# A change to a kernel

A Trainium2 kernel in raw Bass. Each change is traced through the code before it is run; then its result is given, and at the end why.

## The inputs

From the reference program:

~~~python
D_MODEL = 1024
BATCH = 1
SEQ = 256
DEPTH = 1
PLE_DIM = 256
D_POOL = 512
POOL_WINDOWS = (2, 4, 8, 16)
N_POOL_GROUPS = len(POOL_WINDOWS)
POOL_GROUP = D_POOL // N_POOL_GROUPS
D_ATTN = D_MODEL - D_POOL
N_HEADS = 8
HEAD_DIM = D_ATTN // N_HEADS
MOBA_BLOCK = 256
MOBA_TOPK = 3
Q_CHUNK = 32
NUM_BUCKETS = 32
MAX_DISTANCE = 128
D_FF = 2816
CONV_WIDTH = 3
EPS = 1e-6
D_IN = D_POOL + 3 * D_ATTN
DEPTH_2 = 2
N_MEM = 256
N_MIXERS = 3
HEAD_DIM_2 = 64
MIX_HEADS = 12
MIX_WIDTH = MIX_HEADS * HEAD_DIM_2
XA_HEADS = 4
XA_WIDTH = XA_HEADS * HEAD_DIM_2
OUT_IN = MIX_WIDTH + XA_WIDTH
ROPE_THETA = 500000.0
ROT_DIM = HEAD_DIM_2 // 4
LN_EPS = 1e-5
RMS_EPS = 1e-6
DEEPNORM_ALPHA = (2.0 * DEPTH_2) ** 0.25
DEEPNORM_BETA = (8.0 * DEPTH_2) ** -0.25
NSA_KV_HEADS = 4
NSA_GROUP = MIX_HEADS // NSA_KV_HEADS
NSA_KV_WIDTH = NSA_KV_HEADS * HEAD_DIM_2
CMP_LEN = 32
CMP_STRIDE = 16
CMP_HIDDEN = 128
SEL_BLOCK = 64
SEL_TOPK = 16
WINDOW = 512
NSA_QBLOCK = 32
MLA_Q_RANK = 256
def setup_inputs(seed=0):
    out = dict(first_inputs(seed))
    for name, value in second_inputs(seed + 1).items():
        if name != "x":
            out[name + "_2"] = value
    return out
def setup_inputs(seed=0):
    import zlib
    import numpy as np
    out = dict(_drawn_inputs(seed))
    spreads = {}
    factors = {'conv_b': 3.584,
     'nsa_cmp_pe_2': 6.227,
     'mla_q_norm_2': 8.0,
     'mla_kv_norm_2': 8.0,
     'moe_b_grp_2': 6.314,
     'moe_b_exp_2': 8.0}
    for name, (base, spread) in spreads.items():
        noise = np.random.default_rng([zlib.crc32(name.encode()), seed]).standard_normal(out[name].shape)
        drawn = base * np.exp(spread * noise) if base else spread * noise
        out[name] = __import__('jax').numpy.asarray(drawn.astype(out[name].dtype))
    for name, factor in factors.items():
        out[name] = (out[name] * factor).astype(out[name].dtype)
    return out
~~~

## The kernel

This version passes the check below. Parts that the changes do not touch are left out, as marked.

~~~python
from contextlib import ExitStack
import numpy as np
import concourse.bass as bass
from concourse import mybir
F32 = mybir.dt.float32
F32R = mybir.dt.float32r
I32 = mybir.dt.int32
ALU = mybir.AluOpType
ACT = mybir.ActivationFunctionType
AX = mybir.AxisListType
T, D = 256, 1024
KC = 8
# ... lines 13 to 28 left out
def constants():
# ... lines 30 to 44 left out
    for g, w in enumerate((2, 4, 8, 16)):
# ... lines 46 to 69 left out
class Banks:
# ... lines 71 to 74 left out
    def plan(self, stage, n, banks, own=True):
# ... lines 76 to 81 left out
    def work(self, stage, n, own=True):
        self.plan(stage, n, [(self.turn + i) % 4 for i in range(4)], own)
        self.turn = (self.turn + n) % 4
# ... lines 85 to 87 left out
    def ap(self, stage, i):
        return self.psum[self.at[stage, i][0]]
# ... lines 90 to 119 left out
def build(nc, ins, out, const, onehot, scratch):
    ctx = ExitStack()
    with ctx:
# ... lines 123 to 132 left out
        s_cast, s_cut, s_pc = sem("s_cast"), sem("s_cut"), sem("s_pc")
# ... lines 134 to 153 left out
        s_msq, s_mnorm, s_mrope, s_qr, s_kp = (sem(f"s_{n}") for n in ("msq", "mnorm", "mrope", "qr", "kp"))
# ... lines 155 to 161 left out
        B = Banks(psum, [sem(f"s_full{i}") for i in range(8)], [sem(f"s_evac{i}") for i in range(8)])
# ... lines 163 to 170 left out
        with ExitStack() as same:
            hTr, yTr = (same.enter_context(nc.sbuf_tensor(n, [128, KC, T], F32R)) for n in ("hTr", "yTr"))
        hT = sb("hT", [128, KC, T])
        yT = sb("yT", [128, KC, T])
# ... lines 175 to 191 left out
        wge = sb("wge", [128, 2, KC, 20])
# ... lines 193 to 210 left out
        memT = ar(KC * T).rearrange("p (c t) -> p c t", c=KC)
# ... lines 212 to 228 left out
        pj = ar(2 * 2600).rearrange("p (t n) -> p t n", t=2)
        qT2 = ar(6 * T).rearrange("p (c t) -> p c t", c=6)
        xqT = ar(2 * T).rearrange("p (c t) -> p c t", c=2)
# ... lines 232 to 248 left out
        xT = ring[:, 2048:4096].rearrange("p (c t) -> p c t", c=KC)
# ... lines 250 to 257 left out
        pm = ar(2 * 672).rearrange("p (t n) -> p t n", t=2)
        cqT = ar(2 * T).rearrange("p (c t) -> p c t", c=2)
        ckT = ar(T).rearrange("p (c t) -> p c t", c=1)
        xqT2 = ar(2 * T).rearrange("p (c t) -> p c t", c=2)
# ... lines 262 to 284 left out
        gmax, gs, m1, m2, rk = (sm(2) for _ in range(5))
# ... lines 286 to 304 left out
        def cols(w, kc, n0, n):
            return (lambda a: a[:, 0:kc * n].rearrange("p (c n) -> p c n", c=kc),
                    w[:, n0:n0 + n].rearrange("(c p) n -> p c n", p=128))
        w_in, w_up, w_down, w_n = ins["w_in"][0], ins["w_up"][0], ins["w_down"][0], ins["nsa_w_in_2"][0]
        w_m, w_kv, w_o2 = ins["mla_w_in_2"][0], ins["mem_w_kv_2"], ins["w_out_2"]
        units, piece, name_of = [], [], {}
        def unit(name, parts, m=0, n=0):
            u = len(units)
            name_of[name] = u
            before = units[u - 3]["parts_so_far"] if u >= 3 else 0
            units.append(dict(parts=parts, parts_so_far=before + len(parts), pieces=(len(piece), len(piece) + n)))
            for j in range(n):
                piece.append((u, j, m))
        def by_cols(name, w, n0, n):
            unit(name, [cols(w, KC, n0, n)], 2 * n, KC // 2)
# ... lines 320 to 322 left out
        def memory_units(i):
            unit(f"mk{i}", [cols(w_kv[i], KC, 0, 256)])
            unit(f"mv{i}", [cols(w_kv[i], KC, 256, 256)])
        first_half = half_k(w_in, 0, 512)
        unit("in0", [half_k(w_in, 1, 512)], 1024, 4)
        for c in range(1, 4):
            by_cols(f"in{c}", w_in, c * 512, 512)
        memory_units(0)
        for c in range(2):
            by_cols(f"out{c}", ins["w_out"][0], c * 512, 512)
        memory_units(1)
        for u in range(NJ // 2):
            unit(f"up{u}", [(lambda a, gv=gv: a[:, 0:4096].rearrange("p (c n) -> p c n", c=8)[:, :, gv * 256:gv * 256 + 256],
                             w_up[:, gv * DFF + u * 256:gv * DFF + u * 256 + 256].rearrange("(c p) n -> p c n", p=128))
                            for gv in range(2)], 1024, 4)
        for u in range(6):
            n = min(4, NJ - 4 * u)
            unit(f"dn{u}", [(lambda a, n=n: a[:, 0:n * 1024].rearrange("p (c n) -> p c n", c=n),
                             w_down[u * 512:u * 512 + n * 128, :].rearrange("(c p) n -> p c n", p=128))], 1024, n)
        unit("ple", [(lambda a: a[:, 0:2048].rearrange("p (c n) -> p c n", c=2),
                      ins["w_ple"][0].rearrange("(c p) n -> p c n", p=128))])
        for c in range(2):
            by_cols(f"pg{c}", ins["w_ple_gate"][0], c * 512, 512)
        for c in (1, 2, 0):
# ... lines 347 to 359 stand in the diff
        unit("ukv", [(lambda a: a[:, 0:1536], ins["mla_w_ukv_2"][0])])
        by_cols("ob1", w_o2[1], 512, 512)
        def slot_of(name):
            return slots[name_of[name] % 3]
        def loaded(name):
            u = name_of[name]
            return s_w[u % 3], 16 * units[u]["parts_so_far"]
        def first_piece(name):
            return units[name_of[name]]["pieces"][0]
        def used(p, c):
            return s_pc, 2 * p + 1 + c
# ... lines 371 to 390 left out
        B.work("h1", 4)
        B.work("u", 2, own=False)
        for stage in ("rows", "rb", "pe"):
            B.side(stage, 1)
        for stage in ("q", "k", "v"):
            B.work(stage, 2, own=False)
# ... lines 397 to 405 left out
        B.work("mix", 4)
        B.work("out", 4, own=False)
        for stage, n in (("mk1", 1), ("h2a", 2), ("mv1", 2), ("h2b", 2)):
            B.work(stage, n)
        B.work("up", NJ, own=False)
        B.work("p", 1)
        B.plan("dn", 4, [4, 5, 6, 7], own=False)
        B.work("ple", 4)
# ... lines 414 to 420 stand in the diff
        attention_tiles(1, 32, 8)
        B.work("oa", 4, own=False)
        def moe_tiles(i):
            for t in range(2):
                B.work(f"xr{i}{t}", 2)
                B.work(f"lg{i}{t}", 1)
            B.work(f"lt{i}", 1)
            B.work(f"ct{i}", 1)
            settled[f"moe{i}"] = list(B.drains)
# ... lines 430 to 437 stand in the diff
            if n >= 2:
                B.work(f"mt{n - 2}", 2)
        for n in (4, 5):
            B.work(f"mt{n}", 2)
        attention_tiles(2, 32, 8)
        B.work("ob", 4, own=False)
        moe_tiles(1)
        def pair_jobs(heads, make, p0=0):
# ... lines 446 to 461 left out
        def nsa(h, t):
# ... lines 463 to 465 left out
            return dict(
                S=[(q, ksT[r:r + 64, kv + 1 - h % 2, 0:w], w, mk),
                   (q, kwT[r:r + 64, kv + 1 - h % 2, 0:w], w, mk)],
                v=[[pj[:, s, 1536 + kv * 64:1536 + kv * 64 + 64] for s in range(2)],
                   [pj[:, s, 2048 + kv * 64:2048 + kv * 64 + 64] for s in range(2)]],
# ... lines 471 to 476 left out
        def cross(i, xq):
            def make(h, t):
                r, c = 64 * (h % 2), h // 2
                return dict(S=[(xq[r:r + 64, c, t * 128:t * 128 + 128], mkT[r:r + 64, i, c, :], 256, None)],
                            v=[[mv[:, i, s, h * 64:h * 64 + 64] for s in range(2)]])
            return make
        attn = [pair_jobs(8, moba), pair_jobs(12, nsa) + pair_jobs(4, cross(0, xqT), 6),
                pair_jobs(12, mla) + pair_jobs(4, cross(1, xqT2), 6)]
        tiles, count = [0], 0
        for jobs in attn:
            for j in jobs:
                j.update(J=count, q0=tiles[-1], todo=[(q, s) for q, sp in enumerate(j["S"]) for s in range(sp[2] // 128)])
                tiles.append(tiles[-1] + len(j["S"]))
# ... lines 490 to 498 left out
        def sync_program(e):
# ... lines 500 to 567 left out
            def expert_loads(i, held, after):
                s = s_m[i]
                for n in range(NHALF):
# ... lines 571 to 576 left out
                    elif n == 11:
                        e.wait_ge(s_pc, 2 * units[name_of[held[2]]]["pieces"][1])
# ... lines 579 to 607 left out
            expert_loads(0, ("n5", "oa0", "oa1"), ("m0", "m1", "ob0"))
# ... lines 609 to 615 left out
        def tensor_program(e):
            def claim(stage, i):
                sem_, n = B.free(stage, i)
                if n:
                    e.wait_ge(sem_, n)
                return B.ap(stage, i)
            def await_empty(*stages):
                for stage in stages:
                    for sem_, n in B.all_empty(stage):
                        e.wait_ge(sem_, n)
            def turn_row(stage, i0, t, src):
                for c in range(2):
                    bk = claim(stage, i0 + c)
# ... lines 629 to 632 left out
            def turn_cols(stage, src, c0, chunks, step=128):
                for c in range(0, chunks, 2):
                    bk = claim(stage, c // 2)
                    m = min(2, chunks - c)
                    for q in range(2 * m):
                        cc = c0 + (c + q // 2) * step
                        ins_ = e.transpose(bk[:, q * 128:q * 128 + 128], src[:, q % 2, cc:cc + 128], ident)
                    ins_.then_inc(B.sem_full(stage, c // 2))
            def memory_weights(name):
                return slot_of(name)[:, 0:KC * 256].rearrange("p (c n) -> p c n", c=KC)
            def mem_k(i):
                e.wait_ge(*loaded(f"mk{i}"))
                wv = memory_weights(f"mk{i}")
                bk = claim(f"mk{i}", 0)
                for q in range(2):
                    for k in range(KC):
                        ins_ = e.matmul(bk[:, q * 256:q * 256 + 256], wv[:, k, q * 128:q * 128 + 128], memT[:, k, :],
                                        start=(k == 0), stop=(k == KC - 1))
                ins_.then_inc(B.sem_full(f"mk{i}", 0))
            def mem_v(i):
                e.wait_ge(*loaded(f"mv{i}"))
                wv = memory_weights(f"mv{i}")
                for t in range(2):
                    bk = claim(f"mv{i}", t)
                    for k in range(KC):
                        ins_ = e.matmul(bk[:, 0:256], memT[:, k, t * 128:t * 128 + 128], wv[:, k, :],
                                        start=(k == 0), stop=(k == KC - 1))
                    ins_.then_inc(B.sem_full(f"mv{i}", t))
            def memory_beside(i, step):
                if step == 0:
                    claim("kv0", i)
                    e.wait_ge(*loaded("mv0" if i else "mk0"))
                q, k0 = step // 2, 4 * (step % 2)
                for k in range(k0, k0 + 4):
# ... lines 667 to 670 left out
                    ins_ = e.matmul(B.ap("kv0", i)[:, q * 256:q * 256 + 256], l, r, start=(k == 0), stop=(k == KC - 1))
                if step == 3:
                    ins_.then_inc(B.sem_full("kv0", i))
            def three(o, l, r, first, last, group=False):
                for i, (a, b) in enumerate(((0, 0), (0, 1), (1, 0))):
                    ins_ = e.matmul(o, l[a], r[b], start=first and i == 0, stop=last and i == 2, skip_group_check=group)
                return ins_
            def cut(p):
                e.wait_ge(s_cut, p + 1)
                return [a[:, 0:piece[p][2]] for a in pieces[p % 4]]
            def tok3_steps(bks, pair, n, p0, steps, each=2):
                for j in steps:
                    pc = cut(p0 + j)
                    for t in range(2):
                        for q in range(each):
                            c = each * j + q
                            ins_ = three(bks[t][:, 0:n], [a[:, c, t * 128:t * 128 + 128] for a in pair],
                                         [a[:, q * n:q * n + n] for a in pc], c == 0, c == KC - 1)
                        ins_.then_inc(s_pc)
            def two_banks(stage, i0):
                return [claim(stage, i0 + t) for t in range(2)]
            def tok3(stage, i0, pair, n, p0):
                tok3_steps(two_banks(stage, i0), pair, n, p0, range(4))
            def feat3(stage, i0, pair, n, chunk, p0):
                bks = [claim(stage, i0 + c) for c in range(2)]
                for j in range(4):
                    pc = cut(p0 + j)
                    for c in range(2):
                        for h in range(2):
                            for q in range(2):
                                o = q * n + chunk(c, h)
                                ins_ = three(bks[c][:, h * 256:h * 256 + 256], [a[:, o:o + 128] for a in pc],
                                             [a[:, 2 * j + q, :] for a in pair], j == 0 and q == 0 and h == 0,
                                             j == 3 and q == 1 and h == 1, True)
                        ins_.then_inc(s_pc)
            def pairs(c, h):
                return (2 * c + h) * 128
            def out_proj(stage, pair, p0):
                tok3(stage, 0, pair, 512, p0)
                bks = [claim(stage, 2 + t) for t in range(2)]
                for t in range(2):
                    for j in range(4):
                        pc = cut(p0 + 4 + j)
                        for q in range(2):
                            ins_ = three(bks[t][:, :], [a[:, 2 * j + q, t * 128:t * 128 + 128] for a in pair],
                                         [a[:, q * 512:q * 512 + 512] for a in pc], j == 0 and q == 0, j == 3 and q == 1)
                        if t == 0 and j == 3 or t == 1 and j == 0:
                            ins_.then_inc(s_pc, 1)
                        elif t == 1:
                            ins_.then_inc(s_pc, 2)
            def attention(a):
# ... lines 722 to 725 left out
                for u in range(n + 4):
# ... lines 727 to 740 left out
                    if 3 <= u <= n + 2:
                        for i in (2 * u - 6, 2 * u - 5):
                            j = jobs[i]
                            bk = claim(f"t{a}", i)
                            e.wait_ge(s_nm, j["J"] + 1)
                            for o, (q, s) in enumerate(j["todo"]):
# ... lines 747 to 753 left out
                    if u >= 4:
                        two = jobs[2 * u - 8:2 * u - 6]
                        t = two[0]["t"]
                        if t == 0:
                            claim(f"o{a}", two[0]["pair"])
                        if a == 1 and u == 4:
                            await_empty("pt")
# ... lines 761 to 763 left out
                        mm = [[(j["v"][q][s], Tr[j["J"] % 4][:, o * 128:o * 128 + 128]) for o, (q, s) in enumerate(j["todo"])]
# ... lines 765 to 772 left out
            for t in range(2):
                e.wait_ge(s_z, t + 1)
                turn_row("h1", 2 * t, t, z)
            await_empty("h1")
            h1 = (hTr, yTr)
            feat3("u", 0, h1, 512, pairs, first_piece("in0"))
            e.wait_ge(s_cst, 16)
            e.wait_ge(s_early, 16 * 14)
            bk = claim("rows", 0)
            e.transpose(bk[:, 0:NROWS], rows[0:NROWS, :], ident[0:NROWS, 0:NROWS]).then_inc(B.sem_full("rows", 0))
            bk = claim("rb", 0)
            e.wait_ge(s_relx, 1)
            e.matmul(bk[0:8, 0:384], relx[0:33, :], oh[0:33, :], start=True, stop=True).then_inc(B.sem_full("rb", 0))
            bk = claim("pe", 0)
            e.transpose(bk[:, 0:32], pes[0:32, :], ident[0:32, 0:32]).then_inc(B.sem_full("pe", 0))
            feat3("q", 0, h1, 512, pairs, first_piece("in1"))
# ... lines 789 to 791 left out
            feat3("k", 0, h1, 512, pairs, first_piece("in2"))
            tok3("v", 0, h1, 512, first_piece("in3"))
            await_empty("memT")
            attention(0)
            e.wait_ge(s_small, 16 * 11)
            for g in range(4):
                bk = claim("mix", g)
                e.wait_ge(s_mix, g + 1)
                e.matmul(bk[:, 0:256], wpool[:, g, :], uT[:, g, :], start=True, stop=True).then_inc(B.sem_full("mix", g))
            await_empty("o0", "mix")
# ... lines 802 to 808 left out
            await_empty("h2a", "h2b")
            for u in range(NJ // 2):
                feat3("up", 2 * u, h1, 512, lambda c, h: h * 256 + c * 128, first_piece(f"up{u}"))
            e.wait_ge(s_p, 16)
            bk = claim("p", 0)
# ... lines 814 to 816 left out
            acc = [claim("dn", o) for o in range(4)]
            p0 = first_piece("dn0")
            def down_rows(j, outs):
                pc = cut(p0 + j)
                e.wait_ge(s_h2, j + 1)
                for o in outs:
                    t, hf = o // 2, o % 2
                    ins_ = three(acc[o][:, :], [a[:, j, t * 128:t * 128 + 128] for a in (h2h, h2l)],
                                 [a[:, hf * 512:hf * 512 + 512] for a in pc], j == 0, j == NJ - 1)
                return ins_
            for j in range(NJ - 4):
                down_rows(j, range(4)).then_inc(s_pc, 2)
            for t in range(2):
                for j in range(NJ - 4, NJ):
                    ins_ = down_rows(j, (2 * t, 2 * t + 1))
                    if t == 0 and j == NJ - 1 or t == 1 and j == NJ - 4:
                        ins_.then_inc(s_pc, 1)
                    elif t == 1:
                        ins_.then_inc(s_pc, 2)
            e.wait_ge(*loaded("ple"))
            await_empty("p")
            wv = slot_of("ple")[:, 0:2048].rearrange("p (c n) -> p c n", c=2)
            for o in range(4):
                t, hf = o // 2, o % 2
                bk = claim("ple", o)
# ... lines 842 to 848 left out
            await_empty("x2")
            out_proj("pg", h1, first_piece("pg0"))
# ... lines 851 to 853 left out
            await_empty("x3")
            tok3("n", 0, h1, 512, first_piece("n1"))
            tok3("n", 2, h1, 512, first_piece("n2"))
            tok3("n", 4, h1, 512, first_piece("n0"))
            for i in range(4):
                e.wait_ge(*B.empty("n", i))
            for kv in range(2):
                for c in range(0, 5, 2):
                    i = 3 * kv + c // 2
                    bk = claim("kc", i)
                    m = min(2, 5 - c)
                    for q in range(2 * m):
                        c0 = 704 + kv * 256 + (c + q // 2) * 64
                        w = 64 if c == 4 else 128
                        ins_ = e.transpose(bk[0:w, q * 128:q * 128 + 128], pj[:, q % 2, c0:c0 + w], ident)
                    ins_.then_inc(B.sem_full("kc", i))
            e.wait_ge(s_rope, 2)
            turn_cols("ks", pj, 1280 - 64, 5, 64)
            def hidden(kv):
                wv = slot_of("cmp")[:, kv * 2048:kv * 2048 + 2048].rearrange("p (c h) -> p c h", c=16)
                bk = claim(f"ch{kv}", 0)
                for c in range(16):
                    ins_ = e.matmul(bk[:, 0:75].rearrange("p (h n) -> p h n", h=5), wv[:, c, :],
                                    kvX[kv][:, :, 2 * c:2 * c + 225:16], start=(c == 0), stop=(c == 15))
                ins_.then_inc(B.sem_full(f"ch{kv}", 0))
            def compressed(kv):
                e.wait_ge(*B.empty(f"ch{kv}", 0))
                bk = claim(f"cc{kv}", 0)
                for h in range(4):
                    ins_ = e.matmul(bk[0:NCMP, h * 64:h * 64 + 64], hid[:, kv, h * 15:h * 15 + 15], w2c[:, kv, :],
# ... lines 884 to 895 stand in the diff
            compressed(0)
            compressed(1)
            bks, p0 = two_banks("n", 8), first_piece("n3")
            tok3_steps(bks, h1, 512, p0, range(2))
            bk = claim("kt", 0)
            e.wait_ge(s_kcr, 1)
            for h in range(5):
                ins_ = e.transpose(bk[:, h * 15:h * 15 + 15], kcp[0:NCMP, h * 64:h * 64 + 128], ident[0:NCMP, 0:NCMP])
            ins_.then_inc(B.sem_full("kt", 0))
            tok3_steps(bks, h1, 512, p0, range(2, 4))
            await_empty("qt", "kt")
            for t in range(2):
                bk = claim("cs", t)
                for c in range(6):
# ... lines 910 to 921 stand in the diff
                for q in range(4):
# ... lines 923 to 929 stand in the diff
            def experts(i):
                s = s_m[i]
                for t in range(2):
                    e.wait_ge(s_x[t], 4 + 2 * i)
                    turn_row(f"xr{i}{t}", 0, t, x)
                    await_empty(f"xr{i}{t}")
                    bk = claim(f"lg{i}{t}", 0)
                    for k in range(KC):
                        ins_ = e.matmul(bk[0:20, 0:128], wge[:, i, k, :], xT[:, k, t * 128:t * 128 + 128],
                                        start=(k == 0), stop=(k == KC - 1))
                    ins_.then_inc(B.sem_full(f"lg{i}{t}", 0))
                await_empty(f"lg{i}0", f"lg{i}1")
                bk = claim(f"lt{i}", 0)
# ... lines 943 to 945 left out
                bk = claim(f"ct{i}", 0)
# ... lines 947 to 954 left out
                for b, d in enumerate(settled[f"moe{i}"]):
# ... lines 956 to 1055 left out
            def many_tokens(i, s):
# ... lines 1057 to 1073 left out
                for ex in range(16):
# ... lines 1075 to 1084 left out
                    for f in range(4):
# ... lines 1086 to 1089 left out
                        for gv in range(2):
                            for c in range(KC):
                                wv = half_view("gu"[gv], p, ee, c // 4)
                                ins_ = e.matmul(bk[:, gv * 256:gv * 256 + 256], wv[:, c % 4, f * 128:f * 128 + 128],
                                                xT[:, c, :], start=(c == 0), stop=(c == KC - 1))
                        ins_.then_inc(s["uf"])
                    if ex:
                        down(ex - 1)
                down(15)
            experts(0)
            e.wait_ge(s_join, 4)
            for t in range(2):
# ... lines 1102 to 1111 stand in the diff
                ins_ = e.transpose(bk[:, q * 128:q * 128 + 128], pm[:, q % 2, (q // 2) * 128:(q // 2) * 128 + 128], ident)
            ins_.then_inc(B.sem_full("cq", 0))
            bk = claim("ck", 0)
            for q in range(2):
                ins_ = e.transpose(bk[:, q * 128:q * 128 + 128], pm[:, q, 256:384], ident)
            ins_.then_inc(B.sem_full("ck", 0))
            wq_ = slot_of("uq")[:, 0:2304].rearrange("p (c n) -> p c n", c=2)
            wk_ = slot_of("ukv")[:, 0:1536]
            def project(n):
                part, kind = n // 2, n % 2
                for t in range(2):
                    bk = claim(f"mp{n}", t)
# ... lines 1124 to 1131 left out
            def turn_heads(n):
# ... lines 1133 to 1136 left out
                else:
                    await_empty(f"mp{n}")
                    e.wait_ge(s_kp, 2 * part + 2)
                for hh in range(2):
                    bk = claim(f"mt{n}", hh)
# ... lines 1142 to 1147 left out
            await_empty("cq", "ck")
# ... lines 1149 to 1155 left out
            await_empty("o2")
            out_proj("ob", (yTr, hTr), first_piece("ob0"))
            experts(1)
        def vector_program(e):
# ... lines 1160 to 1162 left out
            def evac(stage, i, dst, src, scale=None, full=None):
                e.wait_ge(*(full or B.full(stage, i)))
                if scale is None:
                    e.tensor_copy(dst, src).then_inc(B.sem_empty(stage, i))
                else:
                    e.tensor_scalar(dst, src, scale, None, ALU.mult).then_inc(B.sem_empty(stage, i))
# ... lines 1169 to 1175 left out
            def cut(p0, p1):
                for p in range(p0, p1):
                    u, j, m = piece[p]
                    phi, plo = pieces[p % 4]
                    e.wait_ge(s_cast, p + 1)
                    e.tensor_tensor(plo[:, 0:m], slots[u % 3][:, j * m:j * m + m], phi[:, 0:m].bitcast(F32),
                                    ALU.subtract).then_inc(s_cut)
# ... lines 1183 to 1243 left out
            def attention(a, out_dst):
                jobs = attn[a]
                n = len(jobs) // 2
                for u in range(n + 5):
                    if u < n:
                        ms = unit_stats(jobs[2 * u]["J"] // 2)
                        for i in (2 * u, 2 * u + 1):
# ... lines 1251 to 1256 left out
                            for q, (lq, kk, w, mk) in enumerate(j["S"]):
# ... lines 1258 to 1283 left out
                    if a == 0 and 4 <= u <= 7:
                        cut(first_piece("out0") + u - 4, first_piece("out0") + u - 3)
# ... lines 1286 to 1297 left out
            turned_low("h1", 0, 0, (hTr, yTr))
            cut(0, 1)
            turned_low("h1", 2, 1, (hTr, yTr))
            cut(1, 4)
# ... lines 1302 to 1329 left out
            for n, (stage, dst) in enumerate((("u", uT), ("q", qT), ("k", kT))):
                p0 = first_piece(f"in{n}")
                cut(p0 + 4, p0 + 8)
                evac(stage, 1, dst[:, 2:4, :], B.ap(stage, 1)[:, :].rearrange("p (c t) -> p c t", c=2),
                     -0.125 if stage == "q" else None, used(p0 + 3, 1))
# ... lines 1335 to 1348 left out
            evac("v", 1, vt[:, 1, :], B.ap("v", 1)[:, :], None, used(p0 + 3, 1))
# ... lines 1350 to 1355 left out
            cut(p0 + 4, p0 + 8)
            for t in range(2):
                evac("out", t, z[:, t, 0:512], B.ap("out", t)[:, :], None, used(p0 + 3, t))
            for t in range(2):
                evac("out", 2 + t, z[:, t, 512:1024], B.ap("out", 2 + t)[:, :], None, (s_pc, 2 * p0 + (16 if t else 9)))
# ... lines 1361 to 1364 left out
            cut(p0, p0 + 2)
            evac("mv1", 0, mv[:, 1, 0, :], B.ap("mv1", 0)[:, 0:256])
            turned_low("h2b", 0, 1, (hTr, yTr))
            cut(p0 + 2, p0 + 4)
            for u in range(NJ // 2):
                p0 = first_piece(f"up{u}")
                cut(p0 + 4, p0 + 8)
# ... lines 1372 to 1389 left out
            cut(p0 + 4, p0 + NJ)
            for t in range(2):
                for hf in range(2):
                    evac("dn", 2 * t + hf, z[:, t, hf * 512:hf * 512 + 512], B.ap("dn", 2 * t + hf)[:, :], None,
                         (s_pc, 2 * (p0 + NJ - 4) + (8 if t else 1)))
                add_normed(t, 2, 6 + 2 * t)
            p0 = first_piece("pg0")
            cut(p0, p0 + 2)
            for t in range(2):
                turned_low("x2", 2 * t, t, (hTr, yTr))
            cut(p0 + 2, p0 + 4)
            cut(p0 + 4, p0 + 8)
# ... lines 1402 to 1414 left out
            for hf in range(2):
                gated(0, hf)
                if hf:
                    cut(p0 + 8, p0 + 10)
# ... lines 1419 to 1421 left out
            cut(p0 + 10, p0 + 12)
            def second_row(i, c, n, last):
                evac("n", i, pj[:, 1, c * 512:c * 512 + n], B.ap("n", i)[:, 0:n], None, used(last, 1))
            def rope_heads(t, b0, heads):
                hh = pj[:, t, b0:b0 + heads * 64].rearrange("p (h d) -> p h d", h=heads)
# ... lines 1427 to 1429 left out
            cut(p0 + 4, p0 + 8)
            second_row(1, 1, 512, p0 + 3)
            p0 = first_piece("n2")
            cut(p0 + 4, p0 + 8)
            second_row(3, 2, 512, p0 + 3)
            p0 = first_piece("n0")
            cut(p0 + 4, p0 + 6)
# ... lines 1437 to 1441 left out
            cut(p0 + 6, p0 + 8)
            second_row(5, 0, 512, p0 + 3)
            p0 = first_piece("n4")
            cut(p0 + 4, p0 + 5)
            for t in range(2):
                e.wait_ge(*B.empty("n", t))
                e.wait_ge(*B.empty("n", 4 + t))
# ... lines 1449 to 1455 stand in the diff
            rope(kcm[0][0:NCMP, :, 0:8], kcm[0][0:NCMP, :, 8:16], 2, 0, 8, [4], tk, NCMP).then_inc(s_kcr)
            p0 = first_piece("n3")
            cut(p0 + 4, p0 + 5)
            e.wait_ge(*B.full("kt", 0))
            e.wait_ge(s_kcz, 8)
            for q in range(2):
# ... lines 1462 to 1466 left out
            cut(p0 + 5, p0 + 7)
            second_row(9, 3, 512, p0 + 3)
# ... lines 1469 to 1474 left out
            for t in range(2):
# ... lines 1476 to 1478 left out
                                       cbias[:, t, :].unsqueeze(1).broadcast_to([128, 12, NCMP]), ALU.mult,
                                       ALU.add).then_inc(B.sem_empty("cs", t))
                e.wait_ge(*B.empty("cs", t))
                if t:
                    e.wait_ge(s_csx, 1)
                own.step(e.tensor_reduce(cms[:, 0, :], p3, AX.X, ALU.max))
# ... lines 1485 to 1491 stand in the diff
                if t:
                    e.wait_ge(s_pcn, 1)
                own.step(e.tensor_tensor(p3, p3, cok[:, t, :].unsqueeze(1).broadcast_to([128, 12, NCMP]), ALU.mult))
                settle()
                own.step(e.tensor_reduce(cms[:, 1, :], p3, AX.X, ALU.add))
                settle()
# ... lines 1498 to 1509 left out
            def mixed(stage, gain_loads, p0, ahead):
                cut(p0 + ahead, p0 + 8)
                for t in range(2):
                    add_stats(stage, t, t, 0, used(p0 + 3, t))
                for t in range(2):
                    add_stats(stage, 2 + t, t, 1, (s_pc, 2 * p0 + (16 if t else 9)))
# ... lines 1516 to 1528 left out
            def experts(i):
# ... lines 1530 to 1545 left out
                first_max(oh1, le, m1)
# ... lines 1547 to 1554 left out
                e.tensor_tensor(w4, le, m1.unsqueeze(2).broadcast_to([128, 2, 4]), ALU.subtract).then_inc(s_gx)
# ... lines 1556 to 1559 left out
                own.step(e.tensor_reduce(m1, w4, AX.X, ALU.add))
                settle()
                own.step(e.tensor_tensor(m1, m1, gs, ALU.mult))
                settle()
                own.step(e.reciprocal(m2, m1))
# ... lines 1565 to 1651 left out
                for n in range(64):
                    e.wait_ge(s["ua"], n + 1)
                    tm = tms[n % 3]
                    e.tensor_tensor(tm, tm, psum[1 + n % 3][:, 256:512], ALU.mult).then_inc(s["uv"])
            experts(0)
            p0 = first_piece("m0")
            cut(p0, p0 + 1)
# ... lines 1659 to 1668 stand in the diff
                root.next()
            e.wait_ge(s_rstd, root.n)
            for t in range(2):
                for n, (c0, w) in enumerate(((0, 256), (256, 128))):
                    e.tensor_scalar(pm[:, t, c0:c0 + w], pm[:, t, c0:c0 + w], rsm[:, n, t:t + 1], None,
                                    ALU.mult).then_inc(s_mnorm)
            tr = [a[:, 0:16] for a in tmp4]
            for t in range(2):
                rope(pm[:, t, 384:400], pm[:, t, 400:416], t, 8, 24, [], tr).then_inc(s_mrope)
                e.wait_ge(s_mrope, t + 1)
            e.wait_ge(*B.full("cq", 0))
            for c in range(2):
                ins_ = e.tensor_scalar(cqT[:, c, :], B.ap("cq", 0)[:, c * 256:c * 256 + 256], colv[:, QN + c:QN + c + 1],
# ... lines 1682 to 1687 stand in the diff
                    return
                qk = qks[0][part % 2]
                if part == 2:
                    e.wait_ge(*B.full("mt0", 1))
                evac(f"mp{n}", 1, qk[:, 1, :, :], B.ap(f"mp{n}", 1)[:, 0:384].rearrange("p (h d) -> p h d", h=4))
                for t in range(2):
                    e.wait_ge(*B.empty(f"mp{n}", t))
                    ins_ = rope(qk[:, t, :, 64:80], qk[:, t, :, 80:96], t, 8, 24, [4], trq)
                    ins_.then_inc(s_qr)
                    e.wait_ge(s_qr, 2 * part + t + 1)
            def turned_heads(n):
                part, kind = n // 2, n % 2
                dst, h0 = (qT3, kT3)[kind], 4 * part + 2
                evac(f"mt{n}", 1, dst[0:96, h0:h0 + 2, :], B.ap(f"mt{n}", 1)[0:96, :].rearrange("p (h t) -> p h t", h=2),
# ... lines 1702 to 1707 stand in the diff
            turned_heads(5)
            attention(2, 0)
            mixed("ob", 5, first_piece("ob0"), 4)
            experts(1)
        def scalar_program(e):
            own, squares = Own(s_act), Tally()
            def settle():
                e.wait_ge(s_act, own.n)
            def evac(stage, i, dst, src, scale=None, full=None):
                e.wait_ge(*(full or B.full(stage, i)))
                if scale is None:
                    e.copy(dst, src).then_inc(B.sem_empty(stage, i))
                else:
                    e.mul(dst, src, scale).then_inc(B.sem_empty(stage, i))
# ... lines 1722 to 1735 left out
            def cast(p0, p1):
                for p in range(p0, p1):
                    u, j, m = piece[p]
                    if p == 0:
                        e.wait_ge(s_first, 16)
                    elif j == (0 if u else 2):
                        e.wait_ge(s_w[u % 3], 16 * units[u]["parts_so_far"])
                    if p >= 4:
                        e.wait_ge(s_pc, 2 * (p - 4) + 2)
                    e.copy(pieces[p % 4][0][:, 0:m], slots[u % 3][:, j * m:j * m + m]).then_inc(s_cast)
# ... lines 1746 to 1754 left out
            def attention(a, out_dst):
                jobs = attn[a]
                n = len(jobs) // 2
                for u in range(n + 5):
                    if u < n:
                        ms = unit_stats(jobs[2 * u]["J"] // 2)
                        for i in (2 * u, 2 * u + 1):
# ... lines 1762 to 1766 left out
                            for q, (lq, kk, w, mk) in enumerate(j["S"]):
# ... lines 1768 to 1772 left out
                    if a == 0 and 3 <= u <= 6:
                        cast(first_piece("out0") + u - 3, first_piece("out0") + u - 2)
# ... lines 1775 to 1791 left out
            turned_high("h1", 0, 0, hTr)
            cast(0, 1)
            turned_high("h1", 2, 1, hTr)
            cast(1, 4)
            for n, (stage, dst) in enumerate((("u", uT), ("q", qT), ("k", kT))):
                p0 = first_piece(f"in{n}")
                cast(p0 + 4, p0 + 8)
                evac(stage, 0, dst[:, 0:2, :], B.ap(stage, 0)[:, :].rearrange("p (c t) -> p c t", c=2),
                     -0.125 if stage == "q" else None, used(p0 + 3, 0))
# ... lines 1801 to 1809 left out
            evac("v", 0, vt[:, 0, :], B.ap("v", 0)[:, :], None, used(p0 + 3, 0))
# ... lines 1811 to 1815 left out
            cast(p0 + 4, p0 + 8)
# ... lines 1817 to 1823 left out
            cast(p0, p0 + 2)
            evac("mk1", 0, mkT[:, 1, :, :], B.ap("mk1", 0)[:, :].rearrange("p (c t) -> p c t", c=2))
            turned_high("h2a", 0, 0, hTr)
            cast(p0 + 2, p0 + 4)
            evac("mv1", 1, mv[:, 1, 1, :], B.ap("mv1", 1)[:, 0:256])
            turned_high("h2b", 0, 1, hTr)
            for u in range(NJ // 2):
                p0 = first_piece(f"up{u}")
                cast(p0 + 4, p0 + 8)
                for c, j in enumerate((2 * u, 2 * u + 1)):
                    e.wait_ge(*used(p0 + 3, c))
# ... lines 1835 to 1848 left out
            cast(p0 + 4, p0 + NJ)
# ... lines 1850 to 1852 left out
            cast(p0, p0 + 2)
# ... lines 1854 to 1858 left out
            cast(p0 + 2, p0 + 4)
            cast(p0 + 4, p0 + 8)
            for i in range(4):
                t, hf = i % 2, i // 2
                e.wait_ge(*(used(p0 + 3, t) if hf == 0 else (s_pc, 2 * p0 + (16 if t else 9))))
                e.activation(sgm[:, t, hf * 512:hf * 512 + 512], B.ap("pg", i)[:, :],
                             ACT.Sigmoid).then_inc(B.sem_empty("pg", i))
                if i == 2:
                    cast(p0 + 8, p0 + 10)
            for t in range(2):
                turned_high("x3", 2 * t, t, hTr)
            cast(p0 + 10, p0 + 12)
            def first_row(i, c, n, last):
                evac("n", i, pj[:, 0, c * 512:c * 512 + n], B.ap("n", i)[:, 0:n], None, used(last, 0))
# ... lines 1873 to 1882 left out
            for i, c in ((0, 1), (2, 2), (4, 0)):
                p0 = first_piece(f"n{c}")
                cast(p0 + 4, p0 + 8)
                first_row(i, c, 512, p0 + 3)
# ... lines 1887 to 1893 left out
                    ins_ = e.copy(X[0:64, c + lo - 1:c + m - 1, :], wt[0:64, lo:m, :])
                    if c < 4:
                        ins_ = e.copy(X[64:128, c:c + 2, 0:T - 1], wt[64:128, :, 1:T])
                    ins_.then_inc(B.sem_empty("kc", i))
            p0 = first_piece("n4")
            cast(p0 + 4, p0 + 6)
            keys("ks", ksT)
# ... lines 1901 to 1907 stand in the diff
            for kv in range(2):
                evac(f"cc{kv}", 0, kcm[kv][0:NCMP, :, :], B.ap(f"cc{kv}", 0)[0:NCMP, 0:256].rearrange("p (h d) -> p h d", h=4))
            for i in (6, 7):
                e.wait_ge(*B.empty("n", i))
            e.activation(sgt, pj[:, :, 2304:2340], ACT.Sigmoid).then_inc(s_sgt)
            p0 = first_piece("n3")
            cast(p0 + 4, p0 + 7)
            first_row(8, 3, 512, p0 + 3)
# ... lines 1916 to 1924 stand in the diff
            p0 = first_piece("oa0")
            cast(p0 + 2, p0 + 8)
            scaled_row(1, 9)
            def experts(i):
                s = s_m[i]
                for c in range(2):
                    evac(f"xr{i}0", c, xT[:, 4 * c:4 * c + 4, 0:128],
# ... lines 1932 to 1992 left out
                        if n >= 3:
                            e.wait_ge(s["pl"], n - 2)
                        e.activation(tms[n % 3], psum[1 + n % 3][:, 0:256], ACT.Silu).then_inc(s["ua"])
            experts(0)
            p0 = first_piece("m0")
            cast(p0, p0 + 2)
# ... lines 1999 to 2008 stand in the diff
                for n, (c0, w) in enumerate(((0, 256), (256, 128))):
# ... lines 2010 to 2016 stand in the diff
                if part == 2:
                    e.wait_ge(*B.full(f"mt{n - 4}", 1))
                if kind == 0:
                    evac(f"mp{n}", 0, qk[:, 0, :, :], B.ap(f"mp{n}", 0)[:, 0:384].rearrange("p (h d) -> p h d", h=4))
                    return
                for t in range(2):
                    e.wait_ge(*B.full(f"mp{n}", t))
                    b4 = B.ap(f"mp{n}", t)[:, :].rearrange("p (h d) -> p h d", h=4)
                    e.copy(qk[:, t, :, 0:64], b4[:, :, 0:64])
                    e.copy(vm[:, t, 4 * part:4 * part + 4, :], b4[:, :, 64:128]).then_inc(B.sem_empty(f"mp{n}", t))
            def turned_heads(n):
                part, kind = n // 2, n % 2
                dst, h0 = (qT3, kT3)[kind], 4 * part
                evac(f"mt{n}", 0, dst[0:96, h0:h0 + 2, :], B.ap(f"mt{n}", 0)[0:96, :].rearrange("p (h t) -> p h t", h=2),
# ... lines 2031 to 2036 stand in the diff
            turned_heads(5)
            attention(2, 0)
            p0 = first_piece("ob0")
            cast(p0 + 4, p0 + 8)
            scaled_row(3, 15)
            experts(1)
        def pool_program(e):
# ... lines 2044 to 2162 left out
                    e.sem_inc(s_join, 1)
                e.wait_ge(s_join, 4 * i + 4)
                for t in range(2):
                    inverse_root(rstd[:, t:t + 1])
                    if t == 0:
                        add_shift(4 + 2 * i, 2 + 2 * i)
            experts(0)
# ... lines 2170 to 2175 stand in the diff
                        e.wait_ge(*B.full("mt1", 1))
                    e.drain()
                    e.tensor_copy(qks[1][part % 2][:, t, :, 64:96],
                                  pm[:, t, 384:416].unsqueeze(1).broadcast_to([128, 4, 32])).then_inc(s_kp)
            attention(2)
            e.wait_ge(s_pv, 80)
            norm_gains(1, 0)
# ... lines 2183 to 2227 left out
~~~

## The check

Each version is built for the chip and then run in the instruction-level simulator with its race detector on. The run must end, and the outputs must be finite and agree with the reference within bounds. A version can fail by a data race, a semaphore race, a deadlock, NaN or inf, wrong values, a read of memory that it has not written, or a refusal by the build. The simulator fills memory that was never written with NaN and refuses most reads of bytes that still belong to an earlier tile.

## Change 1, to the kernel above

~~~diff
--- before.py
+++ after.py
@@ -347,13 +347,13 @@
             by_cols(f"n{c}", w_n, c * 512, 512)
         unit("cmp", [(lambda a, kv=kv: a[:, kv * 2048:kv * 2048 + 2048].rearrange("p (c h) -> p c h", c=16),
                       ins["nsa_cmp_w1_2"][0, kv].rearrange("(c p) h -> p c h", p=128)) for kv in range(2)])
-        for c in (4, 3):
-            by_cols(f"n{c}", w_n, c * 512, 512)
-        unit("n5", [cols(w_n, KC, 2560, 36)], KC * 36, 1)
+        by_cols("n4", w_n, 2048, 420)
+        by_cols("n3", w_n, 1536, 512)
+        unit("n5", [cols(w_n, KC, 2468, 128)], KC * 128, 1)
         by_cols("oa0", w_o2[0], 0, 512)
         by_cols("oa1", w_o2[0], 512, 512)
-        by_cols("m0", w_m, 0, 512)
-        by_cols("m1", w_m, 512, 160)
+        by_cols("m0", w_m, 0, 416)
+        by_cols("m1", w_m, 416, 256)
         by_cols("ob0", w_o2[1], 0, 512)
         unit("uq", [(lambda a: a[:, 0:2304].rearrange("p (c n) -> p c n", c=2),
                      ins["mla_w_uq_2"][0].rearrange("(c p) n -> p c n", p=128))])
@@ -414,7 +414,8 @@
         B.work("x2", 4)
         B.work("pg", 4, own=False)
         B.work("x3", 4)
-        B.work("n", 12, own=False)
+        B.work("n", 10, own=False)
+        B.work("xh", 1, own=False)
         for stage, n in (("kc", 6), ("ks", 3), ("ch0", 1), ("ch1", 1), ("qt", 3), ("cc0", 1), ("cc1", 1), ("kt", 1), ("cs", 2),
                          ("kw", 3), ("xq", 1), ("pt", 6)):
             B.side(stage, n)
@@ -430,8 +431,9 @@
             B.plan(f"mo{i}", 4, [4, 5, 6, 7], own=False)
         moe_tiles(0)
         B.work("x4", 4)
-        B.work("m", 4, own=False)
-        for stage, n in (("xq2", 1), ("cq", 1), ("ck", 1)):
+        B.work("m", 2, own=False)
+        B.work("xq2", 1, own=False)
+        for stage, n in (("cq", 1), ("ck", 1)):
             B.work(stage, n)
         for n in range(6):
             B.work(f"mp{n}", 2)
@@ -884,12 +886,12 @@
                                     start=True, stop=True)
                 ins_.then_inc(B.sem_full(f"cc{kv}", 0))
             bks, p0 = two_banks("n", 6), first_piece("n4")
-            tok3_steps(bks, h1, 512, p0, range(3))
+            tok3_steps(bks, h1, 420, p0, range(3))
             e.wait_ge(*loaded("cmp"))
             e.wait_ge(s_kcz, 8)
             await_empty("kc")
             hidden(0)
-            tok3_steps(bks, h1, 512, p0, range(3, 4))
+            tok3_steps(bks, h1, 420, p0, range(3, 4))
             hidden(1)
             e.wait_ge(s_rope, 4)
             turn_cols("qt", pj, 0, 6)
@@ -910,12 +912,16 @@
                     ins_ = e.matmul(bk[:, c * 30:c * 30 + 30], qT2[:, c, t * 128:t * 128 + 128],
                                     kcB[:, c // 3, c % 3, :, :].rearrange("p q n -> p (q n)"), start=True, stop=True)
                 ins_.then_inc(B.sem_full("cs", t))
-            tok3_steps(two_banks("n", 10), h1, 36, first_piece("n5"), range(1), KC)
+            bk, pc = claim("xh", 0), cut(first_piece("n5"))
+            for c in range(KC):
+                ins_ = three(bk[:, 0:256], [a[:, c * 128:c * 128 + 128] for a in pc], [a[:, c, :] for a in h1], c == 0,
+                             c == KC - 1)
+            ins_.then_inc(s_pc, 2)
             e.wait_ge(s_rope, 6)
             turn_cols("kw", pj, 1792 - 64, 5, 64)
-            for i in range(10, 12):
+            for i in range(6, 8):
                 e.wait_ge(*B.empty("n", i))
-            turn_cols("xq", pj, 2340, 2)
+            turn_cols("xq", pj, 2340, 1)
             e.wait_ge(s_pcn, 2)
             for c in range(6):
                 bk = claim("pt", c)
@@ -923,7 +929,7 @@
                     h, t = 2 * c + q // 2, q % 2
                     ins_ = e.transpose(bk[0:NCMP, q * 128:q * 128 + 128], pc3[t][:, h, :], ident)
                 ins_.then_inc(B.sem_full("pt", c))
-            await_empty("ks", "kw", "xq", "cc1")
+            await_empty("ks", "kw", "xq", "xh", "cc1")
             attention(1)
             await_empty("o1")
             out_proj("oa", (yTr, hTr), first_piece("oa0"))
@@ -1102,10 +1108,18 @@
                 e.wait_ge(s_x[t], 5)
                 turn_row("x4", 2 * t, t, x)
             await_empty("x4")
-            tok3("m", 0, h1, 512, first_piece("m0"))
-            tok3("m", 2, h1, 160, first_piece("m1"))
+            tok3("m", 0, h1, 416, first_piece("m0"))
+            bk, p0 = claim("xq2", 0), first_piece("m1")
+            for j in range(4):
+                pc = cut(p0 + j)
+                for c in range(2):
+                    for q in range(2):
+                        o = q * 256 + c * 128
+                        ins_ = three(bk[:, c * 256:c * 256 + 256], [a[:, o:o + 128] for a in pc],
+                                     [a[:, 2 * j + q, :] for a in h1], j == 0 and q == 0 and c == 0,
+                                     j == 3 and q == 1 and c == 1, True)
+                ins_.then_inc(s_pc, 2)
             await_empty("m")
-            turn_cols("xq2", pm, 416, 2)
             bk = claim("cq", 0)
             e.wait_ge(s_mnorm, 4)
             for q in range(4):
@@ -1449,7 +1463,7 @@
                 rope_heads(t, 0, 12)
                 e.wait_ge(s_rope, 3 + t)
             cut(p0 + 5, p0 + 8)
-            second_row(7, 4, 512, p0 + 3)
+            second_row(7, 4, 420, p0 + 3)
             evac("qt", 1, qT2[:, 2:4, :], B.ap("qt", 1)[:, :].rearrange("p (c t) -> p c t", c=2), -0.125)
             e.wait_ge(*B.empty("cc0", 0))
             tk = [a[0:NCMP, 0:32].rearrange("p (h d) -> p h d", h=4) for a in tmp4]
@@ -1485,7 +1499,6 @@
                 settle()
                 e.tensor_tensor(p3, p3, cms[:, 0, :].unsqueeze(2).broadcast_to([128, 12, NCMP]),
                                 ALU.subtract).then_inc(s_csx)
-            second_row(11, 5, 36, first_piece("n5"))
             for t in range(2):
                 p3 = pc3[t]
                 e.wait_ge(s_cse, t + 1)
@@ -1659,10 +1672,9 @@
             for t in range(2):
                 turned_low("x4", 2 * t, t, (hTr, yTr))
             cut(p0 + 1, p0 + 4)
-            for n, (c0, w) in enumerate(((0, 512), (512, 160))):
-                p0 = first_piece(f"m{n}")
-                cut(p0 + 4, p0 + 8)
-                evac("m", 2 * n + 1, pm[:, 1, c0:c0 + w], B.ap("m", 2 * n + 1)[:, 0:w], None, used(p0 + 3, 1))
+            cut(p0 + 4, p0 + 7)
+            evac("m", 1, pm[:, 1, 0:416], B.ap("m", 1)[:, 0:416], None, used(p0 + 3, 1))
+            cut(p0 + 7, p0 + 8)
             e.wait_ge(s_msq, 4)
             for n, w in enumerate((256, 128)):
                 e.tensor_scalar(rsm[:, n, :], sqm[:, n, :], 1.0 / w, 1e-6, ALU.mult, ALU.add).then_inc(s_var)
@@ -1682,6 +1694,8 @@
                                        None, ALU.mult)
             ins_.then_inc(B.sem_empty("cq", 0))
             evac("ck", 0, ckT[:, 0, :], B.ap("ck", 0)[:, 0:256], colv[:, KN:KN + 1])
+            p0 = first_piece("ob0")
+            cut(p0, p0 + 2)
             def project(n):
                 part, kind = n // 2, n % 2
                 if kind:
@@ -1702,6 +1716,8 @@
                      None if kind else -float(96.0 ** -0.5))
             for n in range(6):
                 project(n)
+                if n == 1:
+                    cut(p0 + 2, p0 + 4)
                 if n >= 2:
                     turned_heads(n - 2)
             turned_heads(4)
@@ -1901,7 +1917,7 @@
             cast(p0 + 6, p0 + 7)
             hidden(0)
             cast(p0 + 7, p0 + 8)
-            first_row(6, 4, 512, p0 + 3)
+            first_row(6, 4, 420, p0 + 3)
             hidden(1)
             for i in (0, 2):
                 evac("qt", i, qT2[:, 2 * i:2 * i + 2, :], B.ap("qt", i)[:, :].rearrange("p (c t) -> p c t", c=2), -0.125)
@@ -1916,9 +1932,9 @@
             for t in range(2):
                 e.wait_ge(s_csx, t + 1)
                 e.activation(pc3[t], pc3[t], ACT.Exp).then_inc(s_cse)
-            first_row(10, 5, 36, first_piece("n5"))
+            evac("xh", 0, xqT[:, 1, :], B.ap("xh", 0)[:, 0:256], -0.125, used(first_piece("n5"), 1))
             keys("kw", kwT)
-            evac("xq", 0, xqT, B.ap("xq", 0)[:, :].rearrange("p (c t) -> p c t", c=2), -0.125)
+            evac("xq", 0, xqT[:, 0, :], B.ap("xq", 0)[:, 0:256], -0.125)
             for c in (0, 2, 4):
                 evac("pt", c, PcT2[c][0:NCMP, :, :], B.ap("pt", c)[0:NCMP, :].rearrange("p (h t) -> p h t", h=2))
             attention(1, 0)
@@ -1999,10 +2015,9 @@
             for t in range(2):
                 turned_high("x4", 2 * t, t, hTr)
             cast(p0 + 2, p0 + 4)
-            for n, (c0, w) in enumerate(((0, 512), (512, 160))):
-                p0 = first_piece(f"m{n}")
-                cast(p0 + 4, p0 + 8)
-                evac("m", 2 * n, pm[:, 0, c0:c0 + w], B.ap("m", 2 * n)[:, 0:w], None, used(p0 + 3, 0))
+            cast(p0 + 4, p0 + 7)
+            evac("m", 0, pm[:, 0, 0:416], B.ap("m", 0)[:, 0:416], None, used(p0 + 3, 0))
+            cast(p0 + 7, p0 + 8)
             for sem_, n in B.all_empty("m"):
                 e.wait_ge(sem_, n)
             for t in range(2):
@@ -2010,7 +2025,10 @@
                     if t or n:
                         e.wait_ge(s_msq, 2 * t + n)
                     e.activation(Lb[0][:, 0:w], pm[:, t, c0:c0 + w], ACT.Square, accum_out=sqm[:, n, t:t + 1]).then_inc(s_msq)
-            evac("xq2", 0, xqT2, B.ap("xq2", 0)[:, :].rearrange("p (c t) -> p c t", c=2), -0.125)
+            evac("xq2", 0, xqT2, B.ap("xq2", 0)[:, :].rearrange("p (c t) -> p c t", c=2), -0.125,
+                 used(first_piece("m1") + 3, 1))
+            p0 = first_piece("ob0")
+            cast(p0, p0 + 2)
             def project(n):
                 part, kind = n // 2, n % 2
                 qk = qks[kind][part % 2]
@@ -2031,6 +2049,8 @@
                      None if kind else -float(96.0 ** -0.5))
             for n in range(6):
                 project(n)
+                if n == 1:
+                    cast(p0 + 2, p0 + 4)
                 if n >= 2:
                     turned_heads(n - 2)
             turned_heads(4)
@@ -2170,6 +2190,7 @@
             for n in range(2):
                 inverse_root(rsm[:, n, :])
             e.wait_ge(s_mrope, 2)
+            e.wait_ge(*used(first_piece("m1") + 3, 1))
             for part in range(3):
                 for t in range(2):
                     if part == 2:
~~~

### Trace

1. Hunks, in order.
   - Units: n4 becomes 420 columns from 2048, n5 becomes 128 columns from 2468 (one piece of 1024), m0 becomes 416 columns, m1 becomes 256 columns from 416.
   - Bank plan: "n" 12 to 10, new "xh" of 1, "m" 4 to 2, "xq2" now `own=False`.
   - Tensor, n4: width 420.
   - Tensor, n5: feature-major product into "xh". The "n" waits become 6 and 7, "xq" has one chunk, and "xh" joins the await before attention(1).
   - Tensor, m: tok3 at 416, then m1 feature-major into "xq2". `turn_cols("xq2", ...)` is gone.
   - Vector: `second_row` 7 narrows, 11 goes. The m loop is unrolled. ob0 cuts move to after "ck" and after project(1).
   - Scalar: mirror changes. xqT is written in two halves, and xq2 waits on s_pc.
   - Pool: one more wait before qks[1] is written.

2. Weight columns. 2048+420 = 2468, and 2468+128 = 2596 = 2560+36, the old end. Gates are 2304:2340 and the cross queries 2340:2596, so n4 holds the gates and query features 0–127 and n5 holds features 128–255. For the MLA input, 416+256 = 672. `by_cols` gives m = 2n: 840 for n4, 832 for m0, 512 for m1, four pieces each. n5 has one piece of KC*128 = 1024, filled by `a[:, 0:kc * n]`. No piece exceeds the 1024 of the others. Piece counts stay 4, 1, 4, 4, so every later `first_piece` value is unchanged.

3. n5 product. `a[:, c * 128:c * 128 + 128]` is a 128x128 stationary block of chunk c, and `a[:, c, :]` is 128x256 moving. The output is `bk[:, 0:256]`. Start is at c == 0, stop at c == 7, three products each. That is the form feat3 uses. `ins_.then_inc(s_pc, 2)` raises s_pc from 2p to 2p+2. The old code made the same total in two steps, so cast's `2 * (p - 4) + 2` still holds. The evacuation waits `used(p, 1)` = 2p+2, the last matmul. The Trainium skill states that matmuls complete in program order, so the earlier products are in too.

4. Does m1 corrupt its two halves of one bank? Trip j=0: c=0, q=0 carries start. c=0, q=1 adds. c=1, q=0 has no start and writes columns 256:512. The Trainium skill says first_mm clears the written-bits of the whole bank and a later matmul without it overwrites where bits are clear, so the second half begins by overwriting. Trip j=1 adds in both. Trip j=3 stops at q=1, c=1. The offset `q * 256 + c * 128` matches the 512-wide piece: row chunk 2j+q, column block c. Each j increments s_pc by 2. The result is feature-on-partition, token-on-free, matching xqT2's `"p (c t)"` view. Sound.

5. "xh" bank. n index 10 and xh share the same place in the four-bank rotation, so its predecessor is n6. The claim thus waits for scalar's `first_row(6, ...)`, which scalar issues earlier.

6. A lost wait: the old `two_banks("n", 10)` waited for n6 and n7. Now `turn_cols("kw", pj, 1792 - 64, 5, 64)` reads columns up to 2112, partly n4's, before `for i in range(6, 8)`. Is row 1 (n7) ordered? Row 0 is covered by the xh claim. Row 1 is written by vector's `second_row(7, ...)`, and PE passes `e.wait_ge(s_rope, 6)` first. The sixth s_rope increment is on lines left out, but vector's own `s_rope, 3 + t` wait stands before second_row(7), so counts 5 and 6 come from later vector instructions. VectorE's queue is strict FIFO, and its next op does not start until the pipe drains, so the evacuation has finished by then. The same reliance appears where the first `e.copy(qk...)` carries no increment of its own. Closed.

7. "xq": chunks=1 gives c=0, m=1, q=0 and 1, reading `pj[:, q % 2, 2340:2468]` into `bk[:, 0:256]`. Both rows are covered by n6 and n7. The evacuation reads 0:256 only, so no unwritten PSUM is touched. pj columns from 2468 are now unwritten; the printed readers stop at 2468. Attention(1)'s v at 2048:2304 is covered by the same waits. The new `await_empty(..., "xh", ...)` orders both halves of xqT before cross(0).

8. xqT's second half is written earlier than before, with PE past the "cs" stage. Whether its arena bytes belonged to something still live cannot be seen in the left-out lines; qT2, allocated just before it, is already written by then.

9. The m evacuations. Scalar: cast m0 pieces, `cast(p0 + 4, p0 + 7)` (needs m0 pieces 0–2 consumed), evac m0 at `used(p0+3, 0)`, then `cast(p0 + 7, p0 + 8)`. Vector mirrors it. PE piece p0+3 needs only casts already issued, so no cycle arises. `all_empty("m")` now means 0 and 1, both before the Squares.

10. ob0 pieces. Formerly the n=1 trip of the m loop did `cast(p0 + 4, p0 + 8)` with p0 = m1, which is ob0's first four. Does the change still supply all four before `mixed("ob", 5, ..., 4)`? Pieces 0–1 come after xq2/ck, and 2–3 after project(1). Scalar's xq2 wait already guarantees all of m1 consumed. Vector's cut after project(1) waits on scalar's cast after its project(1), which needs PE's mp1. With m at b, b+1, xq2 at b+2, cq at b+3, ck at b, mp0 takes b+1, b+2 and mp1 takes b+3, b, freed by evacuations that precede these cuts. No cycle.

11. Early writes: with m1 out of `all_empty("m")`, work after the m evacuation may run while m1 still reads h1. Pool's qks[1] gets `e.wait_ge(*used(first_piece("m1") + 3, 1))`. cqT and ckT wait for cq/ck, which PE issues after m1. xqT2 waits on s_pc. Scalar's Square writes Lb[0]: could that lie under h1? Lb's allocation is not printed; out_proj's pair (yTr, hTr) is the attention output, so an attention scratch under it would be unusual. Vector's rope scratch tmp4 is already used with n3 running from h1.

12. Fixed banks `psum[1 + n % 3]` in experts: the work rotation shifts, but the guard loop walks `settled`, recorded per bank after ct, and PE waits `s_join` before x4. The body is left out; the visible form does not depend on the rotation.

13. Forecast. No printed line gives a fault. The riskiest access is kw's read of n7's columns, closed by `e.wait_ge(s_rope, 6)` with VectorE's order. What remains open is hidden arena overlap for xqT and Lb[0]. A pass is expected; a data race would be the next guess.

Verdict before the run: it passes the check (chance of passing: 84 in 100).

### Result

The version passed the check. It also gave the right result on a Trainium2 chip.

## Why change 1 passed

A near version failed with a data race:

~~~text
RaceCondition: Single-core race (core 0)
WRITE(hT) without proper synchronization with prior op READ(hTr) which is PE instruction #3593, but this WRITE is only synchronized with PE instructions through #3569.
Prior Instruction I-6841 :  PE Matmult out=[dt.float32@ps3_set+256:[[512, 128], [1, 256]]] in=[dt.float32r@hTr_set+768:[[2048, 128], [1, 256]], dt.float32r@plo0_set+384:[[1024, 128], [1, 128]]] start_tensor_calc=False stop_tensor_calc=False tile_size=(128, 128) tile_position=(0, 0)  update:S[s_pc]+=2
Current Instruction I-14534 :  PL TensorCopy out=[dt.float32@hT_set+832:[[2048, 128], [96, 4], [1, 32]]] in=[dt.float32@arena_set+384:[[12360, 128], [0, 4], [1, 32]]]  update:S[s_kp]++1
~~~

From that version to this one:

~~~diff
--- before.py
+++ after.py
@@ -2191,4 +2191,5 @@
                 inverse_root(rsm[:, n, :])
             e.wait_ge(s_mrope, 2)
+            e.wait_ge(*used(first_piece("m1") + 3, 1))
             for part in range(3):
                 for t in range(2):
~~~

The easiest place to break was the order between the m1 product and Pool's early writes into `qks[1]`. In the passing kernel "m" had four banks. Scalar's `B.all_empty("m")` therefore covered m1 as well, and the Squares, `s_msq`, vector's rope and Pool's `e.wait_ge(s_mrope, 2)` all followed it.

The change plans `B.work("m", 2, own=False)` and moves m1 to "xq2". The same chain now reaches only m0, while m1 still streams `h1`.

The added `e.wait_ge(*used(first_piece("m1") + 3, 1))` waits for 2p+2 on m1's last piece. That count rides on its last matmul, and the Trainium skill says matmuls complete in program order.

The near version lacks only this line. Its message names a Pool TensorCopy into `hT` updating `s_kp`, against a matmul reading `hTr` and updating `s_pc` by 2. The offsets fit m1's j=1: hTr offset 768 is chunk 3 = 2j+q, and piece offset 384 is q=1, c=1. Each j issues 12 matmuls, so #3569, 24 earlier, is likely m0's last. That the part of `qks[1]` written here lies on `hT` comes from the message; its allocation is not printed. The rule, that a write must be ordered after earlier reads, comes from the message.

The trace in hindsight. The forecast was right. Step 11 decided it: with m1 out of `all_empty("m")`, it put Pool's early write to `qks[1]` behind the added wait. It did not show that part of `qks[1]` overlies `hT`.

Step 6's clause on the pipe drain is no ground for "so the evacuation has finished by then": the Trainium skill calls the drain a start-to-start gap, not a data-visibility fence. What carries it is the strict FIFO queue, with counts 5 and 6 on later vector instructions. The increments behind `s_rope` 5 and 6 are on left-out lines. Its example, the first `e.copy(qk...)`, stands in the scalar program, whose queue is strict FIFO too.

Step 13's "closed by `e.wait_ge(s_rope, 6)` with VectorE's order" holds by the strict FIFO queue. Its "riskiest access is kw's read" is a guess that the near version does not bear out: what failed there was Pool's `qks[1]` write.

Steps 8, 11 (`Lb[0]`) and 12 rested on left-out lines. The run settles these doubts for the simulator only on the paths that it executed, and the chip gave the right result.

To carry over. When a product leaves a stage whose all-banks-empty wait also guarded its input buffer, list every engine that later overwrites that buffer and find the wait that covers the product's own last matmul, on it or on a later matmul.
